# A change to a kernel

A Trainium2 kernel in raw Bass. Each change is traced through the code before it is run; then its result is given, and at the end why.

## The inputs

From the reference program:

~~~python
D_MODEL = 1024
BATCH = 1
SEQ = 256
DEPTH = 2
DEC_BATCH = 8
DEC_SEQ = 4
PAST_LEN = 2048
PAGE_SIZE = 128
MIX_WIDTH = D_MODEL
CONV_WIDTH = MIX_WIDTH // 2
CONV_K = 3
DN_HEADS = 4
DN_HEAD_DIM = (MIX_WIDTH - CONV_WIDTH) // DN_HEADS
DN_WIDTH = DN_HEADS * DN_HEAD_DIM
DN_CONV_K = 4
DN_CHUNK = 64
D_FF = 2816
N_EXPERTS = 8
TOP_K = 2
D_EXPERT = D_FF // 2
N_DENSE = (DEPTH + 1) // 2
N_MOE = DEPTH // 2
DEEPNORM_ALPHA = (2.0 * DEPTH) ** 0.25
DEEPNORM_BETA = (8.0 * DEPTH) ** -0.25
LN_EPS = 1e-5
RMS_EPS = 1e-6
OFF_CB = 0
OFF_CC = OFF_CB + CONV_WIDTH
OFF_CH = OFF_CC + CONV_WIDTH
OFF_QKV = OFF_CH + CONV_WIDTH
OFF_Z = OFF_QKV + 3 * DN_WIDTH
OFF_BETA = OFF_Z + DN_WIDTH
OFF_A = OFF_BETA + DN_HEADS
P_TOTAL = OFF_A + DN_HEADS
kernel_name = 'hymba_conv_gdn_deepnorm_adaln_step'
F32 = jnp.float32
_drawn_inputs = setup_inputs
def setup_inputs(seed: int = 0) -> dict:
    key = jax.random.key(seed)
    ks = jax.random.split(key, 32)
    nrm = jax.random.normal
    d = D_MODEL
    dt = jnp.exp(jax.random.uniform(ks[10], (DEPTH, DN_HEADS), F32, np.log(1e-3), np.log(1e-1)))
    return {
        'x_prompt': nrm(ks[0], (BATCH, SEQ, d), F32),
        'x_sample': nrm(ks[1], (DEC_BATCH, DEC_SEQ, d), F32),
        'state_conv': nrm(ks[2], (DEPTH, DEC_BATCH, CONV_K - 1, CONV_WIDTH), F32),
        'state_dn_conv': nrm(ks[3], (DEPTH, DEC_BATCH, DN_CONV_K - 1, 3 * DN_WIDTH), F32),
        'state_dn': 0.1 * nrm(ks[4], (DEPTH, DEC_BATCH, DN_HEADS, DN_HEAD_DIM, DN_HEAD_DIM), F32),
        'c_prompt': nrm(ks[5], (BATCH, d), F32),
        'c_sample': nrm(ks[6], (DEC_BATCH, d), F32),
        'w_in': nrm(ks[7], (DEPTH, d, P_TOTAL), F32) * d ** -0.5,
        'conv_w': nrm(ks[8], (DEPTH, CONV_K, CONV_WIDTH), F32) * CONV_K ** -0.5,
        'dn_conv_w': nrm(ks[9], (DEPTH, DN_CONV_K, 3 * DN_WIDTH), F32) * DN_CONV_K ** -0.5,
        'a_log': jnp.log(jax.random.uniform(ks[11], (DEPTH, DN_HEADS), F32, 1.0, 16.0)),
        'dt_bias': dt + jnp.log(-jnp.expm1(-dt)),
        'dn_norm_w': 1.0 + 0.02 * nrm(ks[12], (DEPTH, DN_HEAD_DIM), F32),
        'w_out': nrm(ks[13], (DEPTH, MIX_WIDTH, d), F32) * MIX_WIDTH ** -0.5 * DEEPNORM_BETA,
        'w_ada': nrm(ks[14], (DEPTH, d, 6 * d), F32) * d ** -0.5 * 0.2,
        'b_ada': 0.02 * nrm(ks[15], (DEPTH, 6 * d), F32),
        'ln_g': 1.0 + 0.02 * nrm(ks[16], (DEPTH, 2, d), F32),
        'ln_b': 0.02 * nrm(ks[17], (DEPTH, 2, d), F32),
        'w_ff_gate': nrm(ks[18], (N_DENSE, d, D_FF), F32) * d ** -0.5,
        'w_ff_up': nrm(ks[19], (N_DENSE, d, D_FF), F32) * d ** -0.5,
        'w_ff_down': nrm(ks[20], (N_DENSE, D_FF, d), F32) * D_FF ** -0.5 * DEEPNORM_BETA,
        'w_router': nrm(ks[21], (N_MOE, d, N_EXPERTS), F32) * d ** -0.5,
        'b_router': 0.01 * nrm(ks[22], (N_MOE, N_EXPERTS), F32),
        'w_exp_gate': nrm(ks[23], (N_MOE, N_EXPERTS, d, D_EXPERT), F32) * d ** -0.5,
        'w_exp_up': nrm(ks[24], (N_MOE, N_EXPERTS, d, D_EXPERT), F32) * d ** -0.5,
        'w_exp_down': nrm(ks[25], (N_MOE, N_EXPERTS, D_EXPERT, d), F32) * D_EXPERT ** -0.5 * DEEPNORM_BETA,
    }
def setup_inputs(seed=0):
    import zlib
    import numpy as np
    out = dict(_drawn_inputs(seed))
    spreads = {}
    factors = {'dn_norm_w': 7.359, 'b_router': 4.078}
    for name, (base, spread) in spreads.items():
        noise = np.random.default_rng([zlib.crc32(name.encode()), seed]).standard_normal(out[name].shape)
        drawn = base * np.exp(spread * noise) if base else spread * noise
        out[name] = jnp.asarray(drawn.astype(out[name].dtype))
    for name, factor in factors.items():
        out[name] = (out[name] * factor).astype(out[name].dtype)
    return out
~~~

## The kernel

This version passes the check below. Parts that the changes do not touch are left out, as marked.

~~~python
from contextlib import ExitStack
import concourse.bass as bass
from concourse import mybir
F32 = mybir.dt.float32
F32R = mybir.dt.float32r
ALU = mybir.AluOpType
ACT = mybir.ActivationFunctionType
AX_X = mybir.AxisListType.X
P = 128
D = 1024
KT = D // P
NP_ = 256
NSEQ = 8
NT = 4
NS = NSEQ * NT
N = NP_ + NS
# ... lines 17 to 29 left out
NE = 8
DX = FF // 2
XT = DX // P
# ... lines 33 to 42 left out
W_IN = [('k', 8), ('k', 9), ('q', 6), ('q', 7), ('v', 10), ('v', 11),
# ... lines 44 to 48 left out
GRP = {'A': (2, 3, [0, 1, 2, 3]), 'B': (6, 7, [4, 5, 6, 7])}
XCB = -(-DX // 256)
XUP = 2 * XCB
XD_K = [6, XT - 6]
# ... lines 53 to 56 left out
TT = 96
NTT = N // TT
DENSE = 2
CAPS = [min(N, 2 * N // (r + 1)) for r in range(NE)]
CAPS = [c + c % 2 for c in CAPS]
SLOTS = []
# ... lines 63 to 82 stand in the diff
        SLOTS.append((_r, SLOT_OFF[_r] + _rest, P))
        SPREAD.append(1)
        SLOTS.append((_r, SLOT_OFF[_r], _rest))
        SPREAD.append(P // _rest)
    else:
# ... lines 88 to 122 stand in the diff
                    out.append((r, b, 4, CHUNK[b // 4] * P))
# ... lines 124 to 126 left out
def columns(i, w_):
    step = 512 // SPREAD[i]
    return [(a, min(a + step, w_)) for a in range(0, w_, step)]
def boxes(i, w_):
    cs = columns(i, w_)
    wide = cs[0][1] - cs[0][0]
    last = cs[-1][1] - cs[-1][0]
    n_ = SLOTS[i][2]
    if last == wide:
        return [(n_ * len(cs), 0, wide)]
    return [(n_ * len(cs), 0, last), (n_ * (len(cs) - 1), last, wide)]
def rest_tiles(i, ci):
    per = 4 // SPREAD[i]
    return [list(range(j, CHUNK[ci], per)) for j in range(per)]
def halves_of(n_):
    return sum(len(TILES[DENSE + x // 2]) for x in range(n_))
# ... lines 143 to 151 stand in the diff
def paired(l, c):
# ... lines 153 to 160 left out
        for _ in range(n):
# ... lines 162 to 326 left out
Y_AT = {8: (0, 0), 9: (1, 0), 11: (2, 0), 12: (0, 1), 15: (1, 1), 16: (2, 1)}
# ... lines 328 to 390 left out
        elif s[0] in ('pt', 'wo') and s[3] == 0:
# ... lines 392 to 471 left out
def program(nc, ins, outs, steps=None):
    steps = STEPS if steps is None else steps
    with ExitStack() as ctx:
# ... lines 475 to 477 left out
        def S(name):
            if name not in sems:
                sems[name] = ctx.enter_context(nc.semaphore(name))
            return sems[name]
        bank = [ctx.enter_context(nc.psum_tensor(f"bank{i}", [P, 512], F32)) for i in range(8)]
# ... lines 483 to 499 left out
        ident = sb("ident", [P, P])
# ... lines 501 to 528 left out
        def at(name, off, shape, dt=F32):
# ... lines 530 to 596 left out
        X = nc.alloc_sbuf_tensor_at("X", [P, NU, P], F32, offset=hi_at)
# ... lines 598 to 627 left out
        def at_m(name, off, shape, dt=F32):
            n = 1
            for x in shape[1:]:
                n *= x
            assert mask_at + 4 * (off + n) <= limit, (name, mask_at + 4 * (off + n) - limit)
            return nc.alloc_sbuf_tensor_at(name, shape, dt, offset=mask_at + 4 * off)
# ... lines 634 to 647 left out
        YSH = at_m("YSH", 2048, [P, 2, D], F32R)
        YSL = at_m("YSL", 4096, [P, 2, D], F32R)
# ... lines 650 to 655 left out
        ST = at_m("ST", o, [P, len(SLOTS), N], F32R); o += len(SLOTS) * N
        UG = at_m("UG", o, [P, KT, NSLOT])
# ... lines 658 to 666 left out
        HLX = nc.alloc_sbuf_tensor_at("HLX", [P, XT, WMAX], F32R, offset=ul_at)
        HRX = nc.alloc_sbuf_tensor_at("HRX", [P, XT, WMAX], F32, offset=uh_at)
# ... lines 669 to 674 stand in the diff
        EQ = at_m("EQ", o, [TT, NTT, NE]); o += NTT * NE
        SELP = at_m("SELP", o, [TT, 2 * NTT + 1, NE]); o += (2 * NTT + 1) * NE
        SEL = SELP[:, NTT:2 * NTT, :]
# ... lines 678 to 698 stand in the diff
        def x_raw(g):
            return raw_x[g % XRAW][:, 0:XG[g][2] * XG[g][3]]
        def turned(r, ci):
# ... lines 702 to 704 left out
            for f in range(0, CHUNK[ci], 2):
                n_f = min(2, CHUNK[ci] - f)
                out.append((slice(4 * ci + f, 4 * ci + f + n_f), slice(0, w_),
# ... lines 708 to 714 stand in the diff
                dve.wait_ge(S("rest_mm"), REST.index(g) + 1)
            dve.tensor_tensor(lo_x[g % XRAW][:, 0:XG[g][2] * XG[g][3]], x_raw(g),
                              hi_x[XN[g] % XSPLIT][:, 0:XG[g][2] * XG[g][3]].bitcast(F32),
                              ALU.subtract).then_inc(S("x_lo_made"), 1)
# ... lines 719 to 731 left out
        def _(sp):
# ... lines 733 to 745 left out
            def step(s, i, base):
# ... lines 747 to 821 left out
                elif k == 'moe':
                    wg, wu, wd = ins['w_exp_gate'], ins['w_exp_up'], ins['w_exp_down']
                    eids = {}
                    for g, (r, b, kk, w_) in enumerate(XG):
                        if g == 0:
# ... lines 827 to 833 stand in the diff
                            name, v = slot_freed(g)
                            sp.wait_ge(S(name), v)
                        elif g < XRAW:
                            sp.wait_ge(S("x_added"), 4)
                        else:
                            sp.wait_ge(S("x_mm"), g - XRAW + 1)
                        if r < DENSE and b < XUP:
                            src = (wg, wu)[b % 2][0, bass.ds(eid, 1), :, b // 2 * 256:b // 2 * 256 + w_]
                        elif r < DENSE:
                            k0, c0 = XD_K[0] * P * (b % 2), (b - XUP) // 2 * 256
# ... lines 844 to 847 left out
                        else:
                            h, q = DOWN[b - SUP]
# ... lines 850 to 856 stand in the diff
        @block.gpsimd
        def _(pool):
            count = [0]
            def then(ins_):
                count[0] += 1
                ins_.then_inc(S("pool_step"), 1)
                pool.wait_ge(S("pool_step"), count[0])
# ... lines 864 to 930 left out
        def _(pe):
# ... lines 932 to 963 left out
            def rest_block(g):
# ... lines 965 to 983 left out
                else:
                    h, q = DOWN[b - SUP]
                    x_, to = HRX[:, 4 * q:4 * q + kk, P:P + n_], (5 if h else 7)
                    first, last = q == 0, q == 2
                    pe.wait_ge(S("rest_hx_made"), 3 * rs + q + 1)
                    if first and h == 0:
                        pe.wait_ge(S("y_scaled"), DENSE * XDB)
                        pe.wait_ge(S("sc_read"), 4 * rs)
                    elif first:
                        pe.wait_ge(S("slot_hl_made"), 3 * rs + 2)
                w = x_raw(g).rearrange("p (k n) -> p k n", k=kk)
                for k in range(kk):
                    for q, (c0, c1) in enumerate(columns(i, w_)):
# ... lines 997 to 1037 stand in the diff
            def sum_part(x, src, first=False, last=False):
                return pe.matmul(bank[6 + x][:, 0:N], ones[:, :], src, start=first, stop=last)
# ... lines 1040 to 1082 left out
            def step(s, i, base):
# ... lines 1084 to 1480 left out
                elif k == 'moe':
# ... lines 1482 to 1558 left out
                    def slot_masks(i):
# ... lines 1560 to 1574 left out
                        if i == len(SLOTS) - 1:
                            for c in range(NTT):
                                mm = pe.matmul(bank[6 + i % 2][0:1 + NSEQ, N + 8:N + 8 + w_], seqs[0:TT, c // 2, :],
                                               OH[:, c, off:off + w_].bitcast(F32), start=(c == 0), stop=(c == NTT - 1))
# ... lines 1579 to 1587 stand in the diff
                            pe.wait_ge(S("x_gate_read"), r * XCB + j)
                            pe.wait_ge(S("dg_made"), 1)
# ... lines 1590 to 1603 left out
                        else:
                            cb = (b - XUP) // 2
                            k0 = XD_K[0] * (b % 2)
                            if b < XUP + 2:
                                pe.wait_ge(S("xh_split"), r * XCB + (XD_K[0] // 2 if b == XUP else XCB))
# ... lines 1609 to 1620 stand in the diff
                                mm = x_tiles(4 + 2 * (cb % 2) + t, t, g, XHH[:, k0:k0 + kk, :], XHL[:, k0:k0 + kk, :],
# ... lines 1622 to 1643 left out
                    def turn_rest(r, ci):
# ... lines 1645 to 1654 left out
                        for j, fs in enumerate(rest_tiles(i, ci)):
                            w_ = SLOTS[i][2] * len(fs)
                            mm = pe.transpose(bank[(0 if ci == 2 else 4) + j][:, 2 * P:2 * P + w_],
# ... lines 1658 to 1664 stand in the diff
                            w_ = SLOTS[i][2]
                            pe.matmul(bank[b][:, 0:N], YSH[0:w_, 0, d * P:d * P + P], ST[0:w_, i, :], start=True, stop=False)
                            mm = pe.matmul(bank[b][:, 0:N], YSL[0:w_, 0, d * P:d * P + P], ST[0:w_, i, :],
# ... lines 1668 to 1681 stand in the diff
                        if j < 2:
                            for x in range(4):
# ... lines 1684 to 1703 stand in the diff
                    for g in range(XFIRST[DENSE], NX):
# ... lines 1705 to 1707 left out
                        pe.wait_ge(S("x_lo_made"), XN[g] + 1)
# ... lines 1709 to 1736 left out
                        if rs > 0 and b in (0, 2, 4, 6):
                            pair = b // 2
                            pe.wait_ge(S("ysl_made"), halves_of(2 * rs - (1 if pair < 2 else 0)))
                            if pair > 0:
                                pe.wait_ge(S("sc_read"), 4 * (rs - 1) + pair)
                            scatter(r - 1, pair, (6, 7))
                        if len(TILES[r]) > 1 and b in (3, 7, 11):
# ... lines 1744 to 1756 stand in the diff
                            pe.matmul(to, ST[0:w_, i, v], YSH[0:w_, 0, h * 512:h * 512 + 512], start=False, stop=False)
# ... lines 1758 to 1761 left out
        def _(act):
# ... lines 1763 to 1768 left out
            def hi_part(m):
                n, cols = SPLITS[m]
# ... lines 1771 to 1777 stand in the diff
                if XN[g] >= XSPLIT:
                    act.wait_ge(S("x_mm"), XN.index(XN[g] - XSPLIT) + 1)
                act.activation(hi_x[q][:, 0:XG[g][2] * XG[g][3]], x_raw(g), ACT.Copy).then_inc(S("x_hi_made"), 1)
# ... lines 1781 to 1783 left out
            def scale_x(ab):
                for d in range(KT):
                    op = act.activation(xT[:, d, :], xT[:, d, :], ACT.Identity, bias=ab[:, 1, d:d + 1],
                                        scale=ab[:, 0, d:d + 1])
# ... lines 1788 to 1798 left out
            def step(s, i, base):
# ... lines 1800 to 2073 left out
                elif k == 'moe':
# ... lines 2075 to 2090 left out
                    for u in range(0, 2 * KT, 2):
                        v = UG_ORDER.index(u)
                        act.wait_ge(S("ug_full"), v + 1)
# ... lines 2094 to 2125 stand in the diff
                        if b == XUP - 2:
                            act.wait_ge(S("gb_summed"), r + 1)
                            act.copy(GB[:, :], bank[1][:, 0:N]).then_inc(S("gb_made"), 1)
# ... lines 2129 to 2148 left out
                    for g in range(XFIRST[DENSE], NX):
# ... lines 2150 to 2177 left out
                        if b in (1, 5, 9):
                            ci = b // 4
                            act.wait_ge(S("x_mm"), g + 1)
                            if 3 * rs + ci > 0:
# ... lines 2182 to 2202 stand in the diff
                            act.activation(YSH[0:n_, 0, 512 * h:512 * h + 512], (SGX, HFX)[h][0:n_, 1, :],
                                           ACT.Copy).then_inc(S("ysh_made"), 1)
# ... lines 2205 to 2227 left out
        def _(dve):
            count = [0]
            count_u = [0]
            def then(ins_):
                count[0] += 1
                ins_.then_inc(S("dve_step"), 1)
                dve.wait_ge(S("dve_step"), count[0])
# ... lines 2235 to 2290 left out
            def step(s, i, base):
# ... lines 2292 to 2758 left out
                elif k == 'moe':
# ... lines 2760 to 2796 left out
                    def onehot(r):
                        dve.tensor_tensor(OH[:, :, SLOT_OFF[r]:SLOT_OFF[r] + CAPS[r]], rep(IOTA[:, 0:CAPS[r]], 1, NTT),
                                          rep(POSR[:, :, r], 2, CAPS[r]), ALU.is_equal).then_inc(S("onehot_made"), 1)
# ... lines 2800 to 2803 left out
                    ut_lo(2)
# ... lines 2805 to 2816 stand in the diff
                    for x in range(3, 6):
# ... lines 2818 to 2831 stand in the diff
                        then(dve.tensor_reduce(top, PR[:, :, :], AX_X, ALU.add))
                        then(dve.reciprocal(top, top))
# ... lines 2834 to 2841 stand in the diff
                        op.then_inc(S("dg_made"), 1)
                    dve.wait_ge(S("x_scaled"), 2 * l + 2)
                    dve.wait_ge(S("u_split"), QTR * (l + 1))
                    for u in range(1, 2 * KT, 2):
# ... lines 2846 to 2849 left out
                        if u == 3:
                            dve.wait_ge(S("router_dve"), ROUTER_DVE.index("experts_ranked") + 1)
                            gates()
# ... lines 2853 to 2881 stand in the diff
                        if b < XUP and b % 2 == 1:
# ... lines 2883 to 2919 left out
                    def add_slots(n_, pair, banks):
# ... lines 2921 to 2923 left out
                        op.then_inc(S("sc_read"), 1)
                    for g in range(XFIRST[DENSE], NX):
                        r, b, kk, w_ = XG[g]
                        rs = r - DENSE
                        if rs > 0 and b in (1, 3, 5, 7):
# ... lines 2929 to 2934 stand in the diff
                            dve.wait_ge(S("rest_sg_made"), 3 * rs + ci + 1)
# ... lines 2936 to 2940 left out
                        if b in (3, 7, 11):
# ... lines 2942 to 2947 left out
                            dve.tensor_tensor(HFX[0:n_, 0, 0:w_], SGX[0:n_, 0, 0:w_], bank[2][0:n_, 0:w_],
                                              ALU.mult).then_inc(S("slot_hf_made"), 1)
                        if b in (6, 10, 14):
                            ci = (b - 6) // 4
                            dve.wait_ge(S("slot_hh_made"), 3 * rs + ci + 1)
# ... lines 2953 to 2965 stand in the diff
                            dve.wait_ge(S("x_mm"), g + 1)
# ... lines 2967 to 3018 left out
~~~

## The check

Each version is built for the chip and then run in the instruction-level simulator with its race detector on. The run must end, and the outputs must be finite and agree with the reference within bounds. A version can fail by a data race, a semaphore race, a deadlock, NaN or inf, wrong values, a read of memory that it has not written, or a refusal by the build. The simulator fills memory that was never written with NaN and refuses most reads of bytes that still belong to an earlier tile.

## Change 1, to the kernel above

~~~diff
--- before.py
+++ after.py
@@ -63,20 +63,24 @@
 SLOT_OFF = {}
 SPREAD = []
 WMAX = max(CAPS[DENSE:])
+LAST = NE - 2
+LEAST = NE - 1
 SHARED = NE
 TAIL = P // 4
-SHARED_FROM = {DENSE: P + TAIL, DENSE + 1: P}
+SHARED_FROM = {DENSE: P + TAIL, DENSE + 1: P, LEAST: P // 2}
 assert 2 * N - 3 * (SHARED_FROM[DENSE] + 1) <= SHARED_FROM[DENSE + 1]
+assert 2 * N - (NE - DENSE - 1) * (SHARED_FROM[LEAST] + 1) <= 3 * SHARED_FROM[DENSE + 1]
 for _r in SHARED_FROM:
     assert CAPS[_r] - SHARED_FROM[_r] <= TAIL
     CAPS[_r] = SHARED_FROM[_r]
-for _r in range(DENSE, NE):
-    if _r == NE - 1:
-        SLOT_OFF[SHARED] = sum(w_ for _, _, w_ in SLOTS)
-        SHARED_SLOT = len(SLOTS)
-        SLOTS.append((SHARED, SLOT_OFF[SHARED], TAIL))
-        SPREAD.append(P // TAIL)
+UNIT_SLOT = {}
+for _r in (*range(DENSE, LAST), LEAST, SHARED, LAST):
     SLOT_OFF[_r] = sum(w_ for _, _, w_ in SLOTS)
+    if _r >= LEAST:
+        UNIT_SLOT[_r] = len(SLOTS)
+        SLOTS.append((_r, SLOT_OFF[_r], P // 2 if _r == LEAST else TAIL))
+        SPREAD.append(P // SLOTS[-1][2])
+        continue
     _rest = CAPS[_r] - P
     assert _rest <= TAIL
     if _rest > 0:
@@ -88,35 +92,38 @@
         SLOTS.append((_r, SLOT_OFF[_r], CAPS[_r]))
         SPREAD.append(1)
 NSLOT = sum(w_ for _, _, w_ in SLOTS)
-TILES = {r: [i for i, t in enumerate(SLOTS) if t[0] == r] for r in range(DENSE, NE)}
+TILES = {r: [i for i, t in enumerate(SLOTS) if t[0] == r] for r in range(DENSE, LAST + 1)}
 UG_CUT = (0, SLOT_OFF[DENSE + 2], NSLOT)
 UG_ORDER = [0, 2, 4, 1, 3, 5, *range(6, 2 * (D // 128))]
 CHUNK = [4, 4, 3]
 DOWN = [(0, 0), (0, 1), (1, 0), (1, 1), (0, 2), (1, 2)]
 SUP = 4 * len(CHUNK)
 SB = SUP + len(DOWN)
-SHARED_AT = {(0, b): (x,) for x, b in enumerate((1, 3, 5, 7, 8, 10))}
-SHARED_AT.update({(1, b): (6 + b,) for b in range(12)})
+UNIT_OF = (LEAST, SHARED)
+UNIT_AT = (0, 2, 1, 2, 1, 2, 2, 1, 1, 2, 2, 2)
 ROUTER_PE = ("logits_made", "logits_turned", "placed")
 ROUTER_DVE = ("logits_shifted", "sel_made", "experts_ranked")
-SHARED_ACT = ("gate0", "gate1", "turned0", "gate2", "turned1", "turned2", "high0", "high1")
-SHARED_DVE = ("ranked", "hidden0", "hidden1", "hidden2", "low0", "low1")
-SHARED_TURN = {5: 0, 9: 1, 13: 2}
-SHARED_TURN_BANK = (6, 6, 4)
+UNIT_ACT = ("gate0", "gate1", "turned0", "gate2", "turned1", "turned2", "out0", "out1")
+UNIT_DVE = ("hidden0", "hidden1", "hidden2")
+UNIT_TURN = {5: 0, 9: 1, 13: 2}
+def unit_act(u, what):
+    return len(UNIT_ACT) * UNIT_OF.index(u) + UNIT_ACT.index(what) + 1
+def unit_dve(u, what):
+    return 1 + len(UNIT_DVE) * UNIT_OF.index(u) + UNIT_DVE.index(what) + 1
 def x_blocks():
     out = []
-    for r in range(NE):
+    for r in range(LAST + 1):
         if r < DENSE:
             for b in range(XB):
                 if b < XUP:
                     out.append((r, b, KT, min(256, DX - b // 2 * 256)))
                 else:
                     out.append((r, b, XD_K[b % 2], 256))
-                for x in SHARED_AT.get((r, b), ()):
+                for x in range(sum(UNIT_AT[:b]), sum(UNIT_AT[:b + 1])):
                     if x < SUP:
-                        out.append((SHARED, x, 4, CHUNK[x // 4] * P))
+                        out.append((UNIT_OF[r], x, 4, CHUNK[x // 4] * P))
                     else:
-                        out.append((SHARED, x, CHUNK[DOWN[x - SUP][1]], 512))
+                        out.append((UNIT_OF[r], x, CHUNK[DOWN[x - SUP][1]], 512))
         else:
             for b in range(SB):
                 if b < SUP:
@@ -143,9 +150,9 @@
 XG = x_blocks()
 NX = len(XG)
 XFIRST = [next(g for g, t in enumerate(XG) if t[0] == r) for r in range(NE)]
-REST = [g for g, t in enumerate(XG) if DENSE <= t[0] < NE and len(TILES[t[0]]) > 1]
+REST = [g for g, t in enumerate(XG) if DENSE <= t[0] <= LAST and len(TILES[t[0]]) > 1]
 REST_AHEAD = 2
-XN = [sum(t[0] != SHARED for t in XG[:g]) if XG[g][0] != SHARED else None for g in range(NX)]
+XN = [sum(t[0] < LEAST for t in XG[:g]) if XG[g][0] < LEAST else None for g in range(NX)]
 def lows_due(g):
     return [x for x in (g + 2, g + 3) if x < NX and x - g == (2 if x in REST else 3)]
 FIRST3 = (7, 0)
@@ -669,6 +676,7 @@
         BS = at_m("BS", o, [P, 3, 2, 6])
         MV = at_m("MV", o + 40, [P, 3, 2])
         RS = at_m("RS", o + 48, [P, 3]); o += 56
+        scratch = o
         IOTA = at_m("IOTA", o, [TT, WMAX]); o += WMAX
         IDX = at_m("IDX", o, [P, NE]); o += NE
         PR = at_m("PR", o, [TT, NTT, NE]); o += NTT * NE
@@ -678,21 +686,21 @@
         SE2 = at_m("SE2", o, [TT, NTT, NE]); o += NTT * NE
         POSM = at_m("POSM", o, [TT, NTT, NE]); o += NTT * NE
         POSR = at_m("POSR", o, [TT, NTT, NE]); o += NTT * NE
-        GATR = at_m("GATR", o, [TT, NTT, NE + 1]); o += (NTT + 1) * NE
         PP = at_m("PP", o, [TT, NTT, NE, NE]); o += NTT * NE * NE
         RNK = at_m("RNK", o, [TT, NE, NE]); o += NE * NE
         RNX = at_m("RNX", o, [TT, NE, NE]); o += NE * NE
         KEY = at_m("KEY", o, [TT, NE]); o += NE
         NLE = at_m("NLE", o, [TT, NE]); o += NE
         RED = at_m("RED", o, [TT, 8]); o += 8
+        HRS = at_m("HRS", scratch, [P, XT, P // 2])
+        o = max(o, scratch + XT * P // 2)
+        GATR = at_m("GATR", o, [TT, NTT, NE + 1]); o += (NTT + 1) * NE
         EID = at_m("EID", o, [TT, NE + 1], mybir.dt.int32); o += 2 * NE
-        OVER = at_m("OVER", o, [TT, NE + 1]); o += 2 * NE
+        OVER = at_m("OVER", o, [TT, NE + 2]); o += 2 * NE
         GSL = at_m("GSL", o, [P, len(SLOTS)]); o += len(SLOTS)
-        SO = at_m("SO", o, [1 + NSEQ, CAPS[NE - 1]]); o += CAPS[NE - 1]
-        SHX = at_m("SHX", o, [P, 2, P])
-        YHX = at_m("YHX", o, [P, 2 * P], F32R); o += 2 * P
-        YLX = at_m("YLX", o, [P, 2 * P], F32R); o += 2 * P
-        HRS = at_m("HRS", o, [P, XT, TAIL]); o += XT * TAIL
+        SO = at_m("SO", o, [1 + NSEQ, CAPS[LAST]]); o += (CAPS[LAST] + 7) // 8 * 8
+        YX = at_m("YX", o, [P, 768]); o += 768
+        UNIT_Y = {LEAST: 0, SHARED: 512}
         MT9 = at_m("MT9", 2048 + D, [1 + NSEQ, D])
         G7 = at_m("G7", 4096 + D, [P, D])
         block = ctx.enter_context(nc.Block())
@@ -708,7 +716,7 @@
                             bank[b0 + f // 2][:, 0:n_f * w_].rearrange("p (f w) -> p f w", f=n_f)))
             return out
         def x_lo(dve, g):
-            if XG[g][0] == SHARED:
+            if XG[g][0] >= LEAST:
                 return
             dve.wait_ge(S("x_hi_made"), XN[g] + 1)
             if g in REST:
@@ -827,7 +835,7 @@
                             sp.wait_ge(S("router_dve"), ROUTER_DVE.index("experts_ranked") + 1)
                         if b == 0:
                             if r == SHARED:
-                                sp.wait_ge(S("shared_dve"), 1)
+                                sp.wait_ge(S("unit_dve"), 1)
                             eids[r] = sp.value_load(EID[0:1, r:r + 1], min_val=0, max_val=NE - 1)
                         eid = eids[r]
                         if g < RAW:
@@ -850,7 +858,7 @@
                             src = wd[0, bass.ds(eid, 1), 512 * q:512 * q + kk * P, 512 * h:512 * h + 512]
                         sp.dma_start(x_raw(g).rearrange("p (k n) -> p k n", k=kk),
                                      src.rearrange("o (k p) n -> p (o k) n", p=P)).then_inc(S(f"x_full{g % XRAW}"), 16)
-                    sp.wait_ge(S("ugl_made"), NE - DENSE)
+                    sp.wait_ge(S("ugl_made"), LAST + 1 - DENSE)
                     sp.dma_start(GLB[:, 0, :], ins['ln_g'][l, 1:2, :].broadcast_to([P, D])).then_inc(S("p_loaded"), 16)
                     sp.dma_start(GLB[:, 1, :], ins['ln_b'][l, 1:2, :].broadcast_to([P, D])).then_inc(S("p_loaded"), 16)
             walk(step)
@@ -997,41 +1005,46 @@
                         mm = pe.matmul(bank[to][n_ * q:n_ * q + n_, 0:c1 - c0], x_[:, k, :], w[:, k, c0:c1],
                                        start=first and k == 0, stop=last and k == kk - 1)
                 mm.then_inc(S("rest_mm"), 1)
-            def shared_block(g):
-                r, b, kk, w_ = XG[g]
-                i, off = SHARED_SLOT, SLOT_OFF[SHARED]
+            def unit_block(g):
+                u, b, kk, w_ = XG[g]
+                i, off = UNIT_SLOT[u], SLOT_OFF[u]
+                n_ = SLOTS[i][2]
                 pe.wait_ge(S(f"x_full{g % XRAW}"), 16 * (g // XRAW + 1))
-                if b == 6:
+                if b == 0 and u == SHARED:
                     pe.wait_ge(S("y_scaled"), XDB)
                 if b < SUP:
                     ci, up, half = b // 4, b // 2 % 2, b % 2
-                    x_, to = UG[:, 4 * half:4 * half + 4, off:off + TAIL], 4 + up
+                    x_, to = UG[:, 4 * half:4 * half + 4, off:off + n_], 4 + up
                     first, last = half == 0, half == 1
                     if first and ci > 0 and up:
-                        pe.wait_ge(S("shared_dve"), SHARED_DVE.index(f"hidden{ci - 1}") + 1)
+                        pe.wait_ge(S("unit_dve"), unit_dve(u, f"hidden{ci - 1}"))
+                        pe.wait_ge(S("unit_act"), unit_act(u, f"turned{ci - 1}"))
                     elif first and ci > 0:
-                        pe.wait_ge(S("shared_act"), SHARED_ACT.index(f"gate{ci - 1}") + 1)
+                        pe.wait_ge(S("unit_act"), unit_act(u, f"gate{ci - 1}"))
                 else:
                     h, q = DOWN[b - SUP]
-                    x_, to = HRS[:, 4 * q:4 * q + kk, :], 6 + h
+                    x_, to = HRS[:, 4 * q:4 * q + kk, 0:n_], 6 + h
                     first, last = q == 0, q == 2
-                    pe.wait_ge(S("shared_act"), SHARED_ACT.index("turned2" if q == 2 else "turned1") + 1)
+                    pe.wait_ge(S("unit_act"), unit_act(u, "turned2" if q == 2 else "turned1"))
+                    if u == LEAST and first:
+                        pe.wait_ge(S("st_read"), len(SLOTS))
                 w = x_raw(g).rearrange("p (k n) -> p k n", k=kk)
                 for k in range(kk):
                     for q, (c0, c1) in enumerate(columns(i, w_)):
-                        mm = pe.matmul(bank[to][TAIL * q:TAIL * q + TAIL, 0:c1 - c0], x_[:, k, :], w[:, k, c0:c1],
+                        mm = pe.matmul(bank[to][n_ * q:n_ * q + n_, 0:c1 - c0], x_[:, k, :], w[:, k, c0:c1],
                                        start=first and k == 0, stop=last and k == kk - 1)
                 mm.then_inc(S("x_mm"), 1)
-                if b in SHARED_TURN:
-                    ci = SHARED_TURN[b]
-                    to = SHARED_TURN_BANK[ci]
-                    pe.wait_ge(S("shared_dve"), SHARED_DVE.index(f"hidden{ci}") + 1)
-                    if ci == 0:
-                        pe.wait_ge(S("st_read"), len(SLOTS))
-                    if ci == 2:
-                        pe.wait_ge(S("shared_act"), SHARED_ACT.index("gate2") + 1)
-                    n_ = TAIL * CHUNK[ci]
-                    pe.transpose(bank[to][:, 2 * P:2 * P + n_], SHX[0:n_, 1, :], ident[0:n_, 0:n_]).then_inc(S("shared_turned"), 1)
+                if b in UNIT_TURN:
+                    ci = UNIT_TURN[b]
+                    pe.wait_ge(S("unit_dve"), unit_dve(u, f"hidden{ci}"))
+                    if ci > 0:
+                        pe.wait_ge(S("unit_act"), unit_act(u, f"turned{ci - 1}"))
+                    y0 = UNIT_Y[u] + 512 // SPREAD[i]
+                    for j, fs in enumerate(rest_tiles(i, ci)):
+                        r_ = n_ * len(fs)
+                        mm = pe.transpose(bank[5][:, 2 * P + j * P:2 * P + j * P + r_], YX[0:r_, y0 + j * P:y0 + j * P + P],
+                                          ident[0:r_, 0:r_])
+                    mm.then_inc(S("unit_turned"), 1)
             def rest_due(g):
                 if g + REST_AHEAD in REST:
                     rest_block(g + REST_AHEAD)
@@ -1579,9 +1592,9 @@
                         mm.then_inc(S("st_full"), 1)
                     for g in range(XFIRST[DENSE]):
                         r, b, kk, w_ = XG[g]
-                        if r == SHARED:
+                        if r >= LEAST:
                             rest_due(g)
-                            shared_block(g)
+                            unit_block(g)
                             continue
                         j = b // 2
                         if b == XUP - 2:
@@ -1609,12 +1622,10 @@
                             if r == 0 and b == XUP:
                                 pe.wait_ge(S("st_read"), len(SLOTS))
                             if b == XUP:
-                                pe.wait_ge(S("shared_act"), SHARED_ACT.index("gate1" if r == 0 else "turned2") + 1)
-                                pe.wait_ge(S("shared_dve"), SHARED_DVE.index("hidden0" if r == 0 else "hidden2") + 1)
-                            if b == XUP + 2 and r == 0:
-                                pe.wait_ge(S("shared_act"), SHARED_ACT.index("turned0") + 1)
-                            elif b == XUP + 2:
-                                pe.wait_ge(S("shared_dve"), SHARED_DVE.index("low1") + 1)
+                                pe.wait_ge(S("unit_act"), unit_act(UNIT_OF[r], "turned2"))
+                                pe.wait_ge(S("unit_dve"), unit_dve(UNIT_OF[r], "hidden2"))
+                            if b == XUP + 2:
+                                pe.wait_ge(S("unit_act"), unit_act(UNIT_OF[r], "out1"))
                             if b % 2 == 0 and (cb > 1 or r > 0):
                                 pe.wait_ge(S("y_scaled"), r * XDB + (cb - 1))
                             for t in range(2):
@@ -1658,7 +1669,7 @@
                                               HFX[0:w_, 1, j * P:j * P + P], ident[0:w_, 0:w_])
                         mm.then_inc(S("rest_turned"), 1)
                     def scatter(r, pair, banks):
-                        extra = TILES[r][1:] + ([SHARED_SLOT] if r == DENSE + 1 else [])
+                        extra = TILES[r][1:] + ([UNIT_SLOT[u] for u in UNIT_OF] if r == DENSE + 1 else [])
                         for x, b in enumerate(banks):
                             d = 2 * pair + x
                             i = TILES[r][0]
@@ -1668,14 +1679,17 @@
                                            start=False, stop=(not extra))
                         for i in extra:
                             w_ = SLOTS[i][2]
-                            yh, yl = (YHX[:, :], YLX[:, :]) if i == SHARED_SLOT else (YSH[:, 1, :], YSL[:, 1, :])
+                            y0 = 256 + UNIT_Y[SLOTS[i][0]] if SLOTS[i][0] >= LEAST else 0
+                            if y0 and pair == 0:
+                                pe.wait_ge(S("unit_act"), len(UNIT_OF) * len(UNIT_ACT) + 1)
+                                pe.wait_ge(S("unit_dve"), 1 + len(UNIT_OF) * len(UNIT_DVE) + 1)
                             for x, b in enumerate(banks):
                                 d = 2 * pair + x
                                 step = 512 // SPREAD[i]
-                                q, c = d % 4 * P // step * w_, d // 4 * step + d * P % step
-                                pe.matmul(bank[b][:, 0:N], yh[q:q + w_, c:c + P], ST[q:q + w_, i, :], start=False, stop=False)
-                                mm = pe.matmul(bank[b][:, 0:N], yl[q:q + w_, c:c + P], ST[q:q + w_, i, :],
-                                               start=False, stop=True)
+                                q, c = d % 4 * P // step * w_, y0 + d // 4 * step + d * P % step
+                                pe.matmul(bank[b][:, 0:N], YSH[q:q + w_, 1, c:c + P], ST[q:q + w_, i, :], start=False, stop=False)
+                                mm = pe.matmul(bank[b][:, 0:N], YSL[q:q + w_, 1, c:c + P], ST[q:q + w_, i, :],
+                                               start=False, stop=(i == extra[-1]))
                         mm.then_inc(S("sc_full"), 1)
                     def gate_rows(j):
                         pe.wait_ge(read[3], base[3] + j)
@@ -1684,20 +1698,20 @@
                                 mm = pe.transpose(bank[3][0:1 + NSEQ, x * P:x * P + P], mod[:, l, 5 * KT + 4 * j + x, :],
                                                   ident[:, :])
                         else:
-                            w_ = CAPS[NE - 1]
+                            w_ = CAPS[LAST]
                             mm = pe.matmul(bank[3][0:w_, :], SO[:, :], MT9[:, (j - 2) * 512:(j - 1) * 512],
                                            start=True, stop=True)
                         mm.then_inc(full[3], 1)
                     def turn_x(c, h):
                         if (c, h) == (0, 0):
-                            pe.wait_ge(S("sc_read"), 4 * (NE - 1 - DENSE))
+                            pe.wait_ge(S("sc_read"), 4 * (LAST - DENSE))
                             pe.wait_ge(read[3], base[3] + 4)
                         if (c, h) == (2, 0):
-                            pe.wait_ge(S("slot_hl_made"), 3 * (NE - DENSE) - 1)
+                            pe.wait_ge(S("slot_hl_made"), 3 * (LAST + 1 - DENSE) - 1)
                         if (c, h) == (0, 1):
-                            pe.wait_ge(S("slot_hf_made"), 3 * (NE - DENSE))
+                            pe.wait_ge(S("slot_hf_made"), 3 * (LAST + 1 - DENSE))
                         if (c, h) == (1, 1):
-                            pe.wait_ge(S("slot_hl_made"), 3 * (NE - DENSE))
+                            pe.wait_ge(S("slot_hl_made"), 3 * (LAST + 1 - DENSE))
                         for j in range(4):
                             pe.matmul(bank[Y_BANKS[c, h]][0:Y_ROWS[c], j * P:j * P + P],
                                       xT[:, 4 * h + j, c * P:c * P + Y_ROWS[c]], ident[:, :], start=(j == 0), stop=False)
@@ -1744,13 +1758,13 @@
                             turn_rest(r, (b - 3) // 4)
                         if b in (5, 9, 13):
                             turn_h(r, (b - 5) // 4)
-                        if r == NE - 2 and b in (1, 3, 5, 7):
+                        if r == LAST - 1 and b in (1, 3, 5, 7):
                             gate_rows(b // 2)
-                        if r == NE - 1 and b in Y_AT:
+                        if r == LAST and b in Y_AT:
                             turn_x(*Y_AT[b])
-                    i, w_ = len(SLOTS) - 1, CAPS[NE - 1]
+                    i, w_ = len(SLOTS) - 1, CAPS[LAST]
                     for h in range(2):
-                        pe.wait_ge(S("ysl_made"), halves_of(2 * (NE - DENSE) - 1 + h))
+                        pe.wait_ge(S("ysl_made"), halves_of(2 * (LAST + 1 - DENSE) - 1 + h))
                         for c in range(3):
                             to = bank[Y_BANKS[c, h]][0:Y_ROWS[c], :]
                             v = slice(c * P, c * P + Y_ROWS[c])
@@ -1771,7 +1785,7 @@
                 act.wait_ge(S(f"raw_full{n % RAW}"), 16 * (n // RAW + 1))
                 act.activation(hi[half_of(m)][:, 0:cols], raw[:, n % RAW, 0:cols], ACT.Copy).then_inc(S("hi_made"), 1)
             def x_hi(g):
-                if XG[g][0] == SHARED:
+                if XG[g][0] >= LEAST:
                     return
                 q = XN[g] % XSPLIT
                 act.wait_ge(S(f"x_full{g % XRAW}"), 16 * (g // XRAW + 1))
@@ -2094,32 +2108,37 @@
                         act.copy(UG[:, u // 2, 0:UG_CUT[1]], bank[v % 6][:, 0:UG_CUT[1]]).then_inc(S("ug_read_act"), 1)
                         if u in (6, 10, 14):
                             x_hi((u - 6) // 4)
-                    def shared_act(g):
-                        b, w_ = XG[g][1], XG[g][3]
+                    def unit_step(g):
+                        u, b, _, w_ = XG[g]
+                        i = UNIT_SLOT[u]
+                        step, y0, n_u = 512 // SPREAD[i], UNIT_Y[u], SLOTS[i][2]
                         if b in (1, 5, 9):
                             act.wait_ge(S("x_mm"), g + 1)
                             if b > 1:
-                                act.wait_ge(S("shared_dve"), SHARED_DVE.index(f"hidden{b // 4 - 1}") + 1)
-                            for n_, c0, c1 in boxes(SHARED_SLOT, w_):
-                                op = act.activation(SHX[0:n_, 0, c0:c1], bank[4][0:n_, c0:c1], ACT.Silu)
-                            op.then_inc(S("shared_act"), 1)
-                        if b in SHARED_TURN:
-                            ci = SHARED_TURN[b]
-                            n_ = CHUNK[ci]
-                            act.wait_ge(S("shared_turned"), ci + 1)
-                            act.activation(HRS[:, 4 * ci:4 * ci + n_, :],
-                                           bank[SHARED_TURN_BANK[ci]][:, 2 * P:2 * P + TAIL * n_].rearrange(
-                                               "p (f w) -> p f w", f=n_), ACT.Copy).then_inc(S("shared_act"), 1)
+                                act.wait_ge(S("unit_dve"), unit_dve(u, f"hidden{b // 4 - 1}"))
+                            for n_, c0, c1 in boxes(i, w_):
+                                op = act.activation(YX[0:n_, y0 + c0:y0 + c1], bank[4][0:n_, c0:c1], ACT.Silu)
+                            op.then_inc(S("unit_act"), 1)
+                        if b in UNIT_TURN:
+                            ci = UNIT_TURN[b]
+                            act.wait_ge(S("unit_turned"), 3 * UNIT_OF.index(u) + ci + 1)
+                            if (u, ci) == (LEAST, 0):
+                                act.wait_ge(S("dg_made"), 1)
+                            for j, fs in enumerate(rest_tiles(i, ci)):
+                                op = act.activation(HRS[:, 4 * ci + fs[0]:4 * ci + fs[-1] + 1:4 // SPREAD[i], 0:n_u],
+                                                    bank[5][:, 2 * P + j * P:2 * P + j * P + n_u * len(fs)].rearrange(
+                                                        "p (f w) -> p f w", f=len(fs)), ACT.Copy)
+                            op.then_inc(S("unit_act"), 1)
                         if b in (16, 17):
                             h = b - 16
                             act.wait_ge(S("x_mm"), g + 1)
-                            act.activation(YHX[:, P * h:P * h + P], bank[6 + h][:, 0:P], ACT.Copy,
-                                           scale=GSL[:, SHARED_SLOT:SHARED_SLOT + 1]).then_inc(S("shared_act"), 1)
+                            act.activation(YX[:, y0 + step * h:y0 + step * h + step], bank[6 + h][:, 0:step], ACT.Copy,
+                                           scale=GSL[:, i:i + 1]).then_inc(S("unit_act"), 1)
                     for g in range(XFIRST[DENSE]):
                         r, b, kk, w_ = XG[g]
                         x_hi(g + 3)
-                        if r == SHARED:
-                            shared_act(g)
+                        if r >= LEAST:
+                            unit_step(g)
                             continue
                         j = b // 2
                         n_t = w_ // P
@@ -2182,21 +2201,23 @@
                                 act.wait_ge(S("slot_hf_made"), 3 * rs + ci)
                             n_ = SLOTS[TILES[r][0]][2]
                             act.activation(SGX[0:n_, 0, 0:w_], bank[0][0:n_, 0:w_], ACT.Silu).then_inc(S("slot_sg_made"), 1)
-                        if r == NE - 2 and b in (2, 4, 6, 8):
+                        if r == DENSE and b == 2:
+                            act.copy(YSH[:, 1, 256:1024], YX[:, :]).then_inc(S("unit_act"), 1)
+                        if r == LAST - 1 and b in (2, 4, 6, 8):
                             j = b // 2 - 1
                             act.wait_ge(full[3], base[3] + j + 1)
                             if j < 2:
                                 act.copy(MT9[:, j * 512:j * 512 + 512], bank[3][0:1 + NSEQ, :]).then_inc(read[3], 1)
                             else:
-                                n_ = CAPS[NE - 1]
+                                n_ = CAPS[LAST]
                                 act.activation(G7[0:n_, (j - 2) * 512:(j - 1) * 512], bank[3][0:n_, :], ACT.Copy,
                                                scale=GSL[0:n_, len(SLOTS) - 1:len(SLOTS)]).then_inc(read[3], 1)
-                        if b == 13 and r + 1 < NE:
+                        if b == 13 and r < LAST:
                             act.wait_ge(S("x_mm"), XFIRST[r] + SUP)
                             w_ = SLOTS[TILES[r + 1][0]][2]
                             v = slice(SLOTS[TILES[r + 1][0]][1], SLOTS[TILES[r + 1][0]][1] + w_)
                             act.activation(UGH[:, :, 0:w_], UG[:, :, v], ACT.Copy).then_inc(S("ugh_made"), 1)
-                        if r == NE - 1 and b in (16, 17):
+                        if r == LAST and b in (16, 17):
                             h = b - 16
                             n_ = CAPS[r]
                             act.wait_ge(S("yf_made"), h + 1)
@@ -2805,12 +2826,13 @@
                     for r in range(DENSE + 2, NE):
                         onehot(r)
                     tail = OH[:, :, SLOT_OFF[SHARED]:SLOT_OFF[SHARED] + TAIL]
-                    other = PP[:, :, 0:TAIL // NE, :].rearrange("p c a b -> p c (a b)")
-                    for r, to in ((DENSE, tail), (DENSE + 1, other)):
+                    part = [PP[:, :, x:x + TAIL // NE, :].rearrange("p c a b -> p c (a b)") for x in (0, TAIL // NE)]
+                    for r, to in ((DENSE, tail), (DENSE + 1, part[0]), (LEAST, part[1])):
                         op = dve.tensor_tensor(to, rep(IOTA[:, SHARED_FROM[r]:SHARED_FROM[r] + TAIL], 1, NTT),
                                                rep(POSR[:, :, r], 2, TAIL), ALU.is_equal)
                     then(op)
-                    dve.tensor_tensor(tail, tail.bitcast(F32), other, ALU.add).then_inc(S("onehot_made"), 1)
+                    then(dve.tensor_tensor(part[0], part[0], part[1], ALU.add))
+                    dve.tensor_tensor(tail, tail.bitcast(F32), part[0], ALU.add).then_inc(S("onehot_made"), 1)
                     then(dve.tensor_tensor(RNX[:, :, :], RNK[:, :, :], rep(idx, 1, NE), ALU.mult))
                     then(dve.tensor_reduce(RED[:, :], RNX[:, :, :], AX_X, ALU.add))
                     dve.tensor_scalar(EID[:, 0:NE], RED[:, :], -1.0, float(NE), ALU.mult, ALU.add).then_inc(S("router_dve"), 1)
@@ -2818,14 +2840,17 @@
                         ut_lo(x)
                     for q in range(QTR):
                         u_low(l, q)
-                    big = OVER[:, NE:NE + 1]
+                    over = {r: OVER[:, NE + x:NE + x + 1] for x, r in enumerate((DENSE, LEAST))}
                     pick = RED[:, DENSE + 1:DENSE + 2]
-                    then(dve.tensor_tensor(OVER[:, 0:NE], RNK[:, DENSE, :], KEY[:, :], ALU.mult))
-                    then(dve.tensor_reduce(big, OVER[:, 0:NE], AX_X, ALU.add))
-                    then(dve.tensor_scalar(big, big, NE * SHARED_FROM[DENSE] + NE + 0.5, None, ALU.is_gt))
-                    then(dve.tensor_tensor(OVER[:, 0:1], RED[:, DENSE:DENSE + 1], pick, ALU.subtract))
-                    then(dve.scalar_tensor_tensor(OVER[:, 0:1], OVER[:, 0:1], big, pick, ALU.mult, ALU.add))
-                    dve.tensor_scalar(EID[:, NE:NE + 1], OVER[:, 0:1], -1.0, float(NE), ALU.mult, ALU.add).then_inc(S("shared_dve"), 1)
+                    for r, big in over.items():
+                        then(dve.tensor_tensor(OVER[:, 0:NE], RNK[:, r, :], KEY[:, :], ALU.mult))
+                        then(dve.tensor_reduce(big, OVER[:, 0:NE], AX_X, ALU.add))
+                        then(dve.tensor_scalar(big, big, NE * SHARED_FROM[r] + NE + 0.5, None, ALU.is_gt))
+                    for x, (r, big) in enumerate(over.items()):
+                        then(dve.tensor_tensor(OVER[:, 2 + x:3 + x], RED[:, r:r + 1], pick, ALU.subtract))
+                        then(dve.scalar_tensor_tensor(OVER[:, x:x + 1], OVER[:, 2 + x:3 + x], big, OVER[:, 0:1] if x else pick,
+                                                      ALU.mult, ALU.add))
+                    dve.tensor_scalar(EID[:, NE:NE + 1], OVER[:, 1:2], -1.0, float(NE), ALU.mult, ALU.add).then_inc(S("unit_dve"), 1)
                     def gates():
                         dve.wait_ge(S("router_exp"), 1)
                         then(dve.tensor_tensor(PR[:, :, :], PR[:, :, :], SEL[:, :, :], ALU.mult))
@@ -2834,8 +2859,10 @@
                         then(dve.tensor_tensor(PR[:, :, :], PR[:, :, :], rep(top, 2, NE), ALU.mult))
                         then(dve.tensor_tensor(PP[:, :, :, :], rank_of, rep(PR[:, :, :], 2, NE), ALU.mult))
                         then(dve.tensor_reduce(GATR[:, :, 0:NE], PP[:, :, :, :], AX_X, ALU.add))
-                        then(dve.tensor_tensor(GATR[:, :, NE], GATR[:, :, DENSE], GATR[:, :, DENSE + 1], ALU.subtract))
-                        then(dve.scalar_tensor_tensor(GATR[:, :, NE], GATR[:, :, NE], big, GATR[:, :, DENSE + 1], ALU.mult, ALU.add))
+                        for x, (r, big) in enumerate(over.items()):
+                            then(dve.tensor_tensor(EQ[:, :, x], GATR[:, :, r], GATR[:, :, DENSE + 1], ALU.subtract))
+                            then(dve.scalar_tensor_tensor(GATR[:, :, NE], EQ[:, :, x], big, GATR[:, :, NE if x else DENSE + 1],
+                                                          ALU.mult, ALU.add))
                         for c in range(NTT):
                             op = dve.tensor_tensor(DG[:, :, c, :], rep(ident[0:TT, 0:TT], 1, DENSE),
                                                    rep(GATR[:, c, 0:DENSE], 2, TT), ALU.mult)
@@ -2853,29 +2880,26 @@
                         if u in (9, 13):
                             x_lo(dve, (u - 9) // 4)
                     x_lo(dve, 2)
-                    def shared_dve(g):
-                        b, w_ = XG[g][1], XG[g][3]
+                    def unit_step(g):
+                        u, b, _, w_ = XG[g]
+                        i = UNIT_SLOT[u]
+                        y0 = UNIT_Y[u]
+                        y1 = y0 + 512 // SPREAD[i]
                         if b in (3, 7, 11):
                             ci = b // 4
                             dve.wait_ge(S("x_mm"), g + 1)
-                            dve.wait_ge(S("shared_act"), SHARED_ACT.index(f"gate{ci}") + 1)
+                            dve.wait_ge(S("unit_act"), unit_act(u, f"gate{ci}"))
                             if ci > 0:
-                                dve.wait_ge(S("shared_turned"), ci)
-                            for n_, c0, c1 in boxes(SHARED_SLOT, w_):
-                                op = dve.tensor_tensor(SHX[0:n_, 1, c0:c1], SHX[0:n_, 0, c0:c1], bank[5][0:n_, c0:c1], ALU.mult)
-                            op.then_inc(S("shared_dve"), 1)
-                        if b in (16, 17):
-                            h = b - 16
-                            v = slice(P * h, P * h + P)
-                            dve.wait_ge(S("shared_act"), SHARED_ACT.index(f"high{h}") + 1)
-                            dve.scalar_tensor_tensor(YLX[:, v], bank[6 + h][:, 0:P], GSL[:, SHARED_SLOT:SHARED_SLOT + 1],
-                                                     YHX[:, v].bitcast(F32), ALU.mult, ALU.subtract).then_inc(S("shared_dve"), 1)
+                                dve.wait_ge(S("unit_turned"), 3 * UNIT_OF.index(u) + ci)
+                            for n_, c0, c1 in boxes(i, w_):
+                                op = dve.tensor_tensor(YX[0:n_, y1 + c0:y1 + c1], YX[0:n_, y0 + c0:y0 + c1], bank[5][0:n_, c0:c1], ALU.mult)
+                            op.then_inc(S("unit_dve"), 1)
                     for g in range(XFIRST[DENSE]):
                         r, b, kk, w_ = XG[g]
                         for x in lows_due(g):
                             x_lo(dve, x)
-                        if r == SHARED:
-                            shared_dve(g)
+                        if r >= LEAST:
+                            unit_step(g)
                             continue
                         j = b // 2
                         n_t = w_ // P
@@ -2929,6 +2953,10 @@
                             add_slots(4 * (rs - 1) + b // 2, b // 2, (6, 7))
                         for x in lows_due(g):
                             x_lo(dve, x)
+                        if r == DENSE and b == 2:
+                            dve.wait_ge(S("unit_act"), len(UNIT_OF) * len(UNIT_ACT) + 1)
+                            dve.tensor_tensor(YSL[:, 1, 256:1024], YX[:, :], YSH[:, 1, 256:1024].bitcast(F32),
+                                              ALU.subtract).then_inc(S("unit_dve"), 1)
                         if len(TILES[r]) > 1 and b in (2, 6, 10):
                             ci = b // 4
                             dve.wait_ge(S("rest_mm"), REST.index(g + 1) + 1)
@@ -2953,13 +2981,13 @@
                             for v, w_, src in turned(r, ci):
                                 op = dve.tensor_tensor(HLX[:, v, w_], src, HHX[:, v, w_].bitcast(F32), ALU.subtract)
                             op.then_inc(S("slot_hl_made"), 1)
-                        if b == 14 and r + 1 < NE:
+                        if b == 14 and r < LAST:
                             dve.wait_ge(S("ugh_made"), rs + 2)
                             w_ = SLOTS[TILES[r + 1][0]][2]
                             v = slice(SLOTS[TILES[r + 1][0]][1], SLOTS[TILES[r + 1][0]][1] + w_)
                             dve.tensor_tensor(UGL[:, :, 0:w_], UG[:, :, v], UGH[:, :, 0:w_].bitcast(F32),
                                               ALU.subtract).then_inc(S("ugl_made"), 1)
-                        if r == NE - 1 and b in (16, 17):
+                        if r == LAST and b in (16, 17):
                             h = b - 16
                             n_, v = CAPS[r], slice(512 * h, 512 * h + 512)
                             yf = (SGX, HFX)[h][0:n_, 1, :]
~~~

### Trace

1. Hunks in order.
- Tables: `CAPS[7]` drops to 64, new `LEAST`/`LAST`, new slot order, `UNIT_AT` schedule, `XG`, `REST`, `XN`.
- Memory: `HRS` laid over the router scratch, `GATR` moved, `OVER` grows to 10, `SO` gets `CAPS[LAST]`, `YX` replaces `SHX`/`YHX`/`YLX`.
- SP: `unit_dve` and `ugl_made` waits.
- PE: `unit_block` on banks 4 to 7, transposes in bank 5, dense-down waits, `scatter`, tail constants.
- ACT: `unit_step`, one copy of `YX` to `YSH[:, 1, 256:1024]`.
- DVE: three-way tail masks, two overflow flags, gates, hidden products, one subtract into `YSL`.

2. Tables. N=288. Caps for ranks 2 to 7 start at 192, 144, 116, 96, 82, 72 and become 160, 128, 116, 96, 82, 64. The excesses 32, 16, 8 are all at most `TAIL`=32. The asserts give 576-483=93<=128 and 576-325=251<=384. If rank 7 exceeds 64, rank 3 over 128 would need 4*129+4*65=776 tokens of 576, so at most one of the three ranks overflows.

3. Slots are (2,32,128), (2,0,32), (3,160,128), (4,288,116), (5,404,96), (7,500,64), (8,564,32), (6,596,82), so `NSLOT`=678. The second `UG_CUT` piece is 390 columns, inside a bank. The last slot is rank 6, matching `len(SLOTS) - 1` with `CAPS[LAST]`; its mask matmul ends at column 296+82=378. `SO` is evacuated in omitted lines.

4. Schedule. `UNIT_AT` sums to 18=`SB`, so every unit block is emitted: b=1 gives 0,1; b=2 gives 2; b=9 gives 12,13; b=11 gives 16,17. Past b=11 the range is empty. `TILES` stops at rank 6; `REST` tests `<= LAST` before indexing. `XFIRST[7]`=2 exists. `halves_of(10)` reaches `TILES[6]`.

5. Does unit block 1 at g=3 read `UG` k=4..7, columns 500:564, too early? The k=7 piece is u=15, evacuated by DVE from bank 15%6=3. Block (0,1) waits for `x_lo_made` 2, issued at u=13, which alone is too early. The gate-sum uses bank 1 when the last column block has one tile, so dense gate tiles take banks 0,1 and up tiles would take 2,3; then (0,1) overwrites bank 3 and needs the u=15 evacuation first. That wait is in omitted lines. The passing version's same (0,1) block reused the bank, so the suspicion is weak but rests on a line that is not printed. Banks 4 and 5 held u=10 and u=11, both covered by the x_lo chain.

6. Unit shapes. LEAST has n_=64, spread 2. Width 512 gives columns (0,256),(256,512) on rows 0 and 64; width 384 gives boxes (128,0,128),(64,128,256). `rest_tiles` gives [0,2],[1,3], and [0,2],[1] for the third chunk. Transposes read `YX` at 256+128j, 128 rows, and fill bank 5 at 256+128j, ending at 512. `HRS` slices 0:3:2 and 1:4:2 have two entries, 9:10:2 has one. SHARED has one group of step 1. The bytes match.

7. Bank 5 holds the up product and the transposes. The up block b=6 waits for `hidden0` and `turned0`; b=10 for `hidden1` and `turned1`. The transposes wait for `hidden{ci}`. DVE reads the next product after x_mm of b=7, itself after `turned0`. The Trainium skill's PSUM page makes cross-engine access to one bank and quadrant a collision; here each pair is ordered. `first_mm` clears bits, not data, and no group is split by a transpose: turns follow b=5, 9, 13, while up groups are 2-3, 6-7, 10-11.

8. Semaphore counts. ACT emits gate0 (b=1), gate1 then turned0 (b=5), gate2 then turned1 (b=9), turned2 (13), out0 (16), out1 (17): the order of `UNIT_ACT`. DVE emits rank, then three per unit: 1+6=7. The final copy makes `unit_act` 17 and the subtract makes `unit_dve` 8, which are exactly the values `scatter` waits for.

9. `YX` reuse. gate1 waits for hidden0, which read the silu area. hidden1 waits for `unit_turned`. out0 and out1 follow turned2, hence hidden2 and the last transpose. SHARED uses 512:640 and 640:768, disjoint from LEAST.

10. Deadlock? PE at LEAST b=12, inside (0,9), waits for `st_read` 8. The masks alternate banks 6,7 inside the dense loop, after blocks (0,1) to (0,8), so their evacuation comes before (0,9) as well. `turned0` waits for `dg_made`, incremented in `gates()` at u==3, before the DVE loop. PE increments x_mm before its turn waits, so ACT and DVE can reach the steps it needs. SHARED b=0 waits for `y_scaled` of expert 0, whose blocks precede it. No cycle appears.

11. Dense down. Banks 4,5 wait for turned2 and hidden2. Banks 6,7 at `XUP + 2` wait for out1. LEAST down into 6,7 is behind `st_read`; SHARED behind `y_scaled`. These hold.

12. `HRS` is 704 floats over IOTA through most of RED. Does anything there live past the first ACT write? `onehot`, `over`, PR, EQ and PP end in `gates()`, before `dg_made`; `GATR`, `EID`, `OVER`, `GSL` lie beyond `max(o, ...)`. PE reads precede its own transposes. SHARED rewrites `HRS` after a `unit_turned` that follows LEAST's last matmul on PE. Printed users are clear.

13. Tail mask and gates. `part` takes PP 0:4 and 4:8, 32 columns each; IOTA slices 160:192, 128:160, 64:96 fit in 192. `then` separates each dependent DVE operation. Expert: OVER[0]=pick or rank 2, OVER[1]=that or rank 7; flags sit in OVER[8], OVER[9]. The gate loop chains the same way through `GATR[:, :, NE]`. SP reads EID[7] after `experts_ranked` and EID[8] after `unit_dve` 1.

14. Scatter. LEAST: step 256, d=2 gives q=64, c=256; d=7 gives q=64, c=256+256+128=640. SHARED: y0=768, d=7 gives q=96, c=896. `YSH[:, 1]` 0:256 stays with rank 2's rest tile. `MT9` and `G7` alias these rows, but are written at r=5 after PE's `gate_rows`, behind the r=3 scatter executed in r=4. Replicated rows of `ST` and `GSL` for spread 2 come from omitted lines; spread 4 already has two users there.

15. The ACT copy reads `YX` written on ACT. ACT waited for x_mm at (2,1), and PE passed `unit_act` out1 of SHARED before it, so completion is ordered. All 128 partitions of all 768 columns were written by out0/out1. DVE waits for 17. Whether something omitted still lives in `YSH[:, 1, 256:]` at r=2 is not printed.

16. Tail constants. `ugl_made` reaches 1+4=5=`LAST+1-DENSE`. `sc_read` reaches 16. The gate rows use 82 partitions and `GSL` column 7. These agree.

17. Nothing printed fails. The riskiest new access is ACT's `HRS` write over router scratch, closed by `act.wait_ge(S("dg_made"), 1)`; next is the early `UG` read of step 5 and the replication in step 14, both resting on omitted lines. The forecast is a pass.

Verdict before the run: it passes the check (chance of passing: 77 in 100).

### Result

The version passed the check. It also gave the right result on a Trainium2 chip.

## Why change 1 passed

A near version failed with a data race:

~~~text
PsumBankConflict: PSUM bank conflict (core 0): Activation READ(bank4) and the earlier PE WRITE(bank4) both use PSUM bank 4, partitions 0-31, and nothing orders them: the earlier instruction is PE instruction #5035 and engine Activation is only synchronized with PE instructions through #5033.
Prior Instruction I-7143 :  PE Matmult out=[dt.float32@bank4_set+384:[[512, 128], [1, 128]]] in=[dt.float32@ident_set:[[128, 128], [1, 128]], dt.float32@YX_179_set+384:[[768, 128], [1, 128]]] start_tensor_calc=True stop_tensor_calc=True is_transpose=True tile_size=(128, 128) tile_position=(0, 0)  update:S[unit_turned]++1
[cut]
~~~

From that version to this one:

~~~diff
--- before.py
+++ after.py
@@ -101,5 +101,5 @@
 SB = SUP + len(DOWN)
 UNIT_OF = (LEAST, SHARED)
-UNIT_AT = (0, 2, 1, 2, 1, 2, 1, 2, 1, 2, 2, 2)
+UNIT_AT = (0, 2, 1, 2, 1, 2, 2, 1, 1, 2, 2, 2)
 ROUTER_PE = ("logits_made", "logits_turned", "placed")
 ROUTER_DVE = ("logits_shifted", "sel_made", "experts_ranked")
@@ -1019,4 +1019,5 @@
                     if first and ci > 0 and up:
                         pe.wait_ge(S("unit_dve"), unit_dve(u, f"hidden{ci - 1}"))
+                        pe.wait_ge(S("unit_act"), unit_act(u, f"turned{ci - 1}"))
                     elif first and ci > 0:
                         pe.wait_ge(S("unit_act"), unit_act(u, f"gate{ci - 1}"))
@@ -1039,10 +1040,8 @@
                     if ci > 0:
                         pe.wait_ge(S("unit_act"), unit_act(u, f"turned{ci - 1}"))
-                    if ci == 2:
-                        pe.wait_ge(S("unit_act"), unit_act(u, "gate2"))
                     y0 = UNIT_Y[u] + 512 // SPREAD[i]
                     for j, fs in enumerate(rest_tiles(i, ci)):
                         r_ = n_ * len(fs)
-                        mm = pe.transpose(bank[4][:, 2 * P + j * P:2 * P + j * P + r_], YX[0:r_, y0 + j * P:y0 + j * P + P],
+                        mm = pe.transpose(bank[5][:, 2 * P + j * P:2 * P + j * P + r_], YX[0:r_, y0 + j * P:y0 + j * P + P],
                                           ident[0:r_, 0:r_])
                     mm.then_inc(S("unit_turned"), 1)
@@ -2128,5 +2127,5 @@
                             for j, fs in enumerate(rest_tiles(i, ci)):
                                 op = act.activation(HRS[:, 4 * ci + fs[0]:4 * ci + fs[-1] + 1:4 // SPREAD[i], 0:n_u],
-                                                    bank[4][:, 2 * P + j * P:2 * P + j * P + n_u * len(fs)].rearrange(
+                                                    bank[5][:, 2 * P + j * P:2 * P + j * P + n_u * len(fs)].rearrange(
                                                         "p (f w) -> p f w", f=len(fs)), ACT.Copy)
                             op.then_inc(S("unit_act"), 1)
~~~

The place most likely to break was where each unit's turned hidden rows land in PSUM. In `unit_block`, a block that ends a gate group, b=5 or b=9, increments `x_mm` and then issues the transposes. That increment lets ACT start `Silu` on `bank[4]`.

The near version transposed into `bank[4]` too. Nothing made the turn for chunk 0 wait for `gate1`, or the turn for chunk 1 wait for `gate2`; only `ci == 2` waited for `gate2`. The message names the transpose at `bank4_set+384` from `YX_179_set+384`. That is LEAST with j=1, since 256+128=384. ACT was synchronized only through #5033, and the transpose is #5035. The read is likely the `Silu` of `gate1`; the message does not name the chunk.

Here the transposes go to `bank[5]`. Its product reader is DVE, and `pe.wait_ge(S("unit_dve"), unit_dve(u, f"hidden{ci}"))` precedes them. ACT reads them after `unit_turned`. The added `turned{ci - 1}` wait keeps the next up group off `bank[5]` until that read is done.

The rule, from the message and the Trainium skill's PSUM page: two engines on one bank and quadrant must be ordered, even at disjoint columns.

The trace in hindsight. The forecast was right. Step 7 decided it: it orders `hidden{ci}`, the transposes and `turned{ci-1}` on bank 5. Step 12 is false in "over IOTA through most of RED". The sizes 192+8+24+24+56+72+192+64+64+8 make 704, so `HRS` ends exactly after `KEY`; `NLE` and `RED` lie beyond it. The closing line `dg_made` still holds. Step 6's "128 rows" is not true of the third chunk's second LEAST transpose, which has `r_` = 64 and ends at column 448; the code slices `0:r_`, so nothing breaks. Steps 5, 14 and 15 rested partly on left-out lines: the last `UG` piece, the replicated `ST` and `GSL` rows, and other users of `YSH[:, 1, 256:]`. The simulator pass settles those for the simulator, and the chip result was also right.

To carry over. When transposes move into a PSUM bank that also holds a matmul product, and the readers are not held until PE's writes to that bank are done, check that PE waits for that product's reader before the transposes, and for the transposes' reader before the next group, even at disjoint columns.
